# A change to a kernel

A Trainium2 kernel in Tile for eight cores. Each change is traced through the code before it is run; then its result is given, and at the end why.

## The inputs

From the reference program:

~~~python
D_MODEL = 1024
BATCH = 1
SEQ = 256
DEPTH = 2
HEAD_DIM = 64
FOX_HEADS = 8
SB_HEADS = 8
DIFF_HEADS = 4
DIFF_VDIM = 2 * HEAD_DIM
FOX_WIDTH = FOX_HEADS * HEAD_DIM
SB_WIDTH = SB_HEADS * HEAD_DIM
DIFF_QK_WIDTH = DIFF_HEADS * 2 * HEAD_DIM
DIFF_V_WIDTH = DIFF_HEADS * DIFF_VDIM
BRANCH_WIDTH = 512
N_BRANCHES = 3
Q_BLOCK = 128
FFN_DIM = 3584
N_EXPERTS = 8
TOP_K = 2
RMS_EPS = 1e-6
ALIBI_MAX_BIAS = 8.0
N_DENSE = (DEPTH + 1) // 2
N_MOE = DEPTH // 2
SPLIT_SIZES = (FOX_WIDTH, FOX_WIDTH, FOX_WIDTH, FOX_HEADS,
               SB_WIDTH, SB_WIDTH, SB_WIDTH,
               DIFF_QK_WIDTH, DIFF_QK_WIDTH, DIFF_V_WIDTH,
               N_BRANCHES * D_MODEL)
IN_DIM = sum(SPLIT_SIZES)
kernel_name = 'hybrid_fox_stickbreak_diffattn_moe_block'
_drawn_inputs = setup_float32
def setup_float32(seed: int = 0) -> dict:
    key = jax.random.key(0)
    ks = jax.random.split(key, 20)
    f32 = jnp.float32
    def nrm(k, shape, s):
        return jax.random.normal(k, shape, f32) * s
    return {
        'x': nrm(ks[0], (BATCH, SEQ, D_MODEL), 1.0),
        'c': nrm(ks[1], (BATCH, D_MODEL), 1.0),
        'w_ada': nrm(ks[2], (DEPTH, 2, D_MODEL, 3 * D_MODEL), D_MODEL ** -0.5),
        'b_ada': nrm(ks[3], (DEPTH, 2, 3 * D_MODEL), 0.01),
        'norm_g': 1.0 + nrm(ks[4], (DEPTH, 4, D_MODEL), 0.02),
        'w_in': nrm(ks[5], (DEPTH, D_MODEL, IN_DIM), D_MODEL ** -0.5),
        'fox_f_bias': 2.0 + nrm(ks[6], (DEPTH, FOX_HEADS), 0.5),
        'diff_lambda': nrm(ks[7], (DEPTH, 4, HEAD_DIM), 0.1),
        'diff_subln_g': 1.0 + nrm(ks[8], (DEPTH, DIFF_VDIM), 0.02),
        'w_branch': nrm(ks[9], (DEPTH, N_BRANCHES, BRANCH_WIDTH, D_MODEL), BRANCH_WIDTH ** -0.5),
        'w_out': nrm(ks[10], (DEPTH, D_MODEL, D_MODEL), D_MODEL ** -0.5),
        'ffn_w_gate': nrm(ks[11], (N_DENSE, D_MODEL, FFN_DIM), D_MODEL ** -0.5),
        'ffn_w_up': nrm(ks[12], (N_DENSE, D_MODEL, FFN_DIM), D_MODEL ** -0.5),
        'ffn_w_down': nrm(ks[13], (N_DENSE, FFN_DIM, D_MODEL), FFN_DIM ** -0.5),
        'moe_router': nrm(ks[14], (N_MOE, D_MODEL, N_EXPERTS), D_MODEL ** -0.5),
        'moe_w_gate': nrm(ks[15], (N_MOE, N_EXPERTS, D_MODEL, FFN_DIM), D_MODEL ** -0.5),
        'moe_w_up': nrm(ks[16], (N_MOE, N_EXPERTS, D_MODEL, FFN_DIM), D_MODEL ** -0.5),
        'moe_w_down': nrm(ks[17], (N_MOE, N_EXPERTS, FFN_DIM, D_MODEL), FFN_DIM ** -0.5),
    }
def setup_float32(seed=0):
    import zlib
    import numpy as np
    out = dict(_drawn_inputs(seed))
    spreads = {}
    factors = {}
    for name, (base, spread) in spreads.items():
        noise = np.random.default_rng([zlib.crc32(name.encode()), seed]).standard_normal(out[name].shape)
        drawn = base * np.exp(spread * noise) if base else spread * noise
        out[name] = __import__('jax').numpy.asarray(drawn.astype(out[name].dtype))
    for name, factor in factors.items():
        out[name] = (out[name] * factor).astype(out[name].dtype)
    return out
def setup_inputs():
    return {k: jnp.asarray(v).astype(jnp.bfloat16) for k, v in setup_float32(0).items()}
~~~

## The kernel

This version passes the check below. Parts that the changes do not touch are left out, as marked.

~~~python
import math
from concourse import mybir
import concourse.bass as bass
from concourse.masks import make_identity
BF = mybir.dt.bfloat16
HF = mybir.dt.float16
F32 = mybir.dt.float32
AF = mybir.ActivationFunctionType
OP = mybir.AluOpType
AX = mybir.AxisListType
C8 = ("core_a", "core_b", "hbm")
G = [list(range(8))]
# ... lines 13 to 18 stand in the diff
        "w_ada": (None, None, None, C8),
        "b_ada": (None, None, C8),
        "w_branch": (None, None, None, C8),
        "ffn_w_gate": (None, None, C8),
        "ffn_w_up": (None, None, C8),
        "ffn_w_down": (None, C8, None),
        "moe_w_gate": (None, None, None, C8),
        "moe_w_up": (None, None, None, C8),
        "moe_w_down": (None, None, C8, None),
    }
def kernel(tc, ins, outs):
# ... lines 30 to 35 left out
    def wload(o, i):
        n = 1
        for d in o.shape:
            n *= d
        cost = 2 * n * (2 if o.shape[-1] < 256 else 1) / 330e3
        ins_ = nc.sync.dma_start(out=o, in_=i)
        tot = cost
        for q in range(len(last) - 1, -1, -1):
            if tot + last[q][1] > LIMIT:
                tc.add_manual_dep(ins_.ins, last[q][0].ins.name,
                                  mybir.DependencyInfo(mybir.DependencyClass.Sync, mybir.DependencyReason.DATA), reason="pace")
                break
            tot += last[q][1]
        last.append((ins_, cost))
        return ins_
    def after(a, b):
        tc.add_manual_dep(a.ins, b.ins.name,
                          mybir.DependencyInfo(mybir.DependencyClass.NoSync, mybir.DependencyReason.DATA), reason="order")
    phase = {"load": None, "members": []}
    def act(*a, **k):
        ins_ = nc.scalar.activation(*a, **k)
        if phase["load"] is not None:
            after(ins_, phase["load"])
        phase["members"].append(ins_)
        return ins_
    def act_phase(load):
        ins_ = load()
        for m in phase["members"]:
            after(ins_, m)
        if phase["load"] is not None:
            after(ins_, phase["load"])
        phase["load"] = ins_
        phase["members"] = []
    def exp_phase():
        act_phase(lambda: nc.scalar.preload_act_table_set("natural_log_exp_and_others"))
    with tc.sbuf_pool(name="const", bufs=1) as cp, tc.sbuf_pool(name="wgt", bufs=1) as wp, \
            tc.sbuf_pool(name="act", bufs=1) as ap, tc.sbuf_pool(name="sm", bufs=1) as sp, \
            tc.psum_pool(name="ps", bufs=1) as pp:
        ident = cp.tile([128, 128], HF, name="ident")
        make_identity(nc, ident[:])
        identb = cp.tile([128, 128], BF, name="identb")
        make_identity(nc, identb[:])
        ones = cp.tile([128, 128], HF, name="ones")
        nc.vector.memset(ones[:], 1.0)
        cmask = cp.tile([128, 128], HF, name="cmask")
        nc.vector.memset(cmask[:], 0.0)
        nc.gpsimd.affine_select(out=cmask[:], in_=cmask[:], pattern=[[-1, 128]], compare_op=OP.is_ge, fill=NEG, base=0, channel_multiplier=1)
        smask = cp.tile([128, 128], HF, name="smask")
        nc.vector.memset(smask[:], 0.0)
        nc.gpsimd.affine_select(out=smask[:], in_=smask[:], pattern=[[1, 128]], compare_op=OP.is_gt, fill=NEG, base=0, channel_multiplier=-1)
        smul = cp.tile([128, 128], F32, name="smul")
        nc.vector.memset(smul[:], 1.0)
        nc.gpsimd.affine_select(out=smul[:], in_=smul[:], pattern=[[1, 128]], compare_op=OP.is_gt, fill=0.0, base=0, channel_multiplier=-1)
        ntri = cp.tile([128, 128], F32, name="ntri")
        nc.vector.memset(ntri[:], -1.0)
        nc.gpsimd.affine_select(out=ntri[:], in_=ntri[:], pattern=[[-1, 128]], compare_op=OP.is_ge, fill=0.0, base=0, channel_multiplier=1)
        none = cp.tile([128, 128], F32, name="none")
        nc.vector.memset(none[:], -1.0)
        ctri = cp.tile([128, 128], F32, name="ctri")
        nc.vector.memset(ctri[:], -1.0)
        nc.gpsimd.affine_select(out=ctri[:], in_=ctri[:], pattern=[[1, 128]], compare_op=OP.is_ge, fill=0.0, base=0, channel_multiplier=-1)
        big = cp.tile([128, 384], F32, name="big")
        nc.vector.memset(big[:], 0.0)
        nc.gpsimd.affine_select(out=big[:], in_=big[:], pattern=[[-1, 384]], compare_op=OP.is_ge, fill=NEG, base=128, channel_multiplier=1)
        sl = ap.tile([128, 4, 256], F32, name="sl", tag="oe")
        nc.gpsimd.iota(sl[:, 0, :], pattern=[[1, 256]], base=0, channel_multiplier=0, allow_small_or_imprecise_dtypes=True)
        for h in (3, 2, 1, 0):
            nc.vector.tensor_scalar_mul(sl[:, h, :], sl[:, 0, :], float(2.0 ** (-8.0 * (h + 1) / 4)))
        half = nc.vector.snap(pid_dve % 2)
# ... lines 105 to 110 stand in the diff
        nc.vector.memset(prow[:], 0.0)
        first = nc.scalar.dma_start(out=prow[0:8, :], in_=ins["c"].rearrange("o (k p) -> (o k) p", p=128))
        def slot(nm):
            return wp.tile([128, 12288], BF, name=nm, tag="big", bufs=5)
        wada = {}
        adas = slot("adas")
        def load_ada(l, h):
            t = adas[:, 3072 * (2 * l + h):3072 * (2 * l + h) + 3072].rearrange("p (k f) -> p k f", k=8)
            src = ins["w_ada"][l, h].rearrange("(k p) f -> p k f", p=128)
            for q in range(4):
                wload(t[:, 2 * q:2 * q + 2], src[:, 2 * q:2 * q + 2])
            wada[l, h] = t
        load_ada(0, 0)
        x_sb = ap.tile([128, 2, D], BF, name="x_sb", tag="yr")
        for t in range(2):
            wload(x_sb[:, t], ins["x"][0].rearrange("(t p) d -> p t d", p=128)[:, t])
        nc.scalar.dma_start(out=prow[8:72, :], in_=ins["norm_g"].rearrange("l n (k p) -> (l n k) p", p=128))
        first = nc.scalar.dma_start(out=prow[72:84, :], in_=ins["b_ada"].rearrange("l h (t p) -> (l h t) p", p=128))
        phase["members"].append(first)
        nc.scalar.dma_start(out=prow[84:86, :], in_=ins["diff_subln_g"][:, :])
        exp_phase()
        par = cp.tile([128, 128], F32, name="par")
        ppar = pp.tile([128, 1024], BF, name="ppar", tag="bank5")
        nc.tensor.transpose(ppar[:, 0:8], prow[0:8, :], identb[0:8, 0:8])
        c_sb = cp.tile([128, 8], F32, name="c_sb")
        nc.vector.tensor_copy(c_sb[:], ppar[:, 0:8])
        ppar2 = pp.tile([128, 1024], BF, name="ppar2", tag="bank6")
        nc.tensor.transpose(ppar2[:, 0:128], prow[:], identb[:])
        nc.vector.tensor_copy(par[:], ppar2[:, 0:128])
        gall = par[:, 8:72].rearrange("p (l n k) -> p l n k", l=2, n=4)
        bada = par[:, 72:84].rearrange("p (a t) -> p a t", t=3)
        subgf = par[:, 84:86]
        fb = cp.tile([128, 2], BF, name="fb")
        dlam = cp.tile([128, 2, 4, 64], BF, name="dlam")
# ... lines 145 to 150 stand in the diff
        nc.sync.dma_start(out=xo[:], in_=ins["x"][0, bass.ds(pid_sp * 32, 32), :])
        W = {}
        def load_mixer(l):
            wi = ins["w_in"][l].rearrange("(k p) f -> p k f", p=128)
            hdp = pid_sp // 2
            sl_ = slot(f"mix{l}")
            o = [0]
            def part(n, k):
                o[0] += n
                return sl_[:, o[0] - n:o[0]].rearrange("p (k f) -> p k f", k=k)
# ... lines 161 to 165 left out
            to = part(1024, 1)[:, 0, :]
            tf = part(8, 8)
            for j, b in enumerate([3080, 3592, 4104]):
                for q in range(2):
                    wload(t2[:, 4 * q:4 * q + 4, 128 * j:128 * j + 128], wi[:, 4 * q:4 * q + 4, bass.ds(hdp * 128 + b, 128)])
                if j == 0:
                    wload(tf, wi[:, :, bass.ds(pid_sp + 1536, 1)])
            for j, b in enumerate([0, 1544, 512, 2056, 1024, 2568]):
                wload(t1[:, :, 64 * j:64 * j + 64], wi[:, :, bass.ds(pid_sp * 64 + b, 64)])
            for j in range(3):
                for q in range(2):
                    wload(t3[:, 4 * q:4 * q + 4, 128 * j:128 * j + 128], wi[:, 4 * q:4 * q + 4, bass.ds(pid_sp * 128 + 4616 + 1024 * j, 128)])
            wload(tb[0:64], ins["w_branch"][l, 0].rearrange("(r p) f -> p r f", p=64))
            wload(tb[64:128], ins["w_branch"][l, 1].rearrange("(r p) f -> p r f", p=64))
# ... lines 180 to 186 stand in the diff
            u = usrc.rearrange("(k p) f -> p k f", p=128)
# ... lines 188 to 197 stand in the diff
            load_ada(l, h)
        cs = cp.tile([128, 8], F32, name="cs")
        act(cs[:], c_sb[:], AF.Exp, scale=-1.0)
        nc.vector.tensor_scalar_add(cs[:], cs[:], 1.0)
        nc.vector.reciprocal(cs[:], cs[:])
        nc.vector.tensor_tensor(cs[:], cs[:], c_sb[:], op=OP.mult)
        csil = cp.tile([128, 8, 2], HF, name="csil")
        nc.vector.tensor_copy(csil[:, :, 0], cs[:])
        nc.vector.tensor_tensor(csil[:, :, 1], cs[:], csil[:, :, 0], op=OP.subtract)
# ... lines 207 to 212 left out
        def ada(l, h):
            ps = pp.tile([128, 512], F32, name=f"ada{l}{h}", tag="bank7")
            ada_mm(ps, 0, l, h)
            r = cp.tile([128, 3], F32, name=f"adar{l}{h}")
            nc.vector.tensor_reduce(r[:], ps[:, 0:6].rearrange("p (t a) -> p t a", a=2), axis=AX.X, op=OP.add)
            return r
        def gather(dst, src, pattern, **kw):
            with tc.collective(replica_groups=G, shared_outs=[dst], sems=1) as cc:
                (r,) = cc.sems
                n = cc.remote_dma_broadcast_einops(dst, src, remote_sem=r, **{kw.get("kind", "repeat"): pattern})
                cc.wait_inc(r, n, acquire=[dst])
        ps = ada(0, 0)
        m0 = cp.tile([128, 3], F32, name="m0")
        nc.vector.tensor_tensor(m0[:], ps[:], bada[:, 0, :], op=OP.add)
        M0 = cp.tile([128, 24], F32, name="M0")
        gather(M0[:].rearrange("p (r t) -> p r t", t=3), m0[:], "R p t -> S p R t")
        mods[0, 0] = M0[:]
        def prep(l, h):
            m = mods[l, h]
            A = cp.tile([128, 8], F32, name=f"A{l}{h}")
            nc.vector.tensor_scalar_add(A[:], m[:, 8:16], 1.0)
            nc.vector.tensor_tensor(A[:], A[:], gall[:, l, 2 * h, :], op=OP.mult)
            GG = cp.tile([128, 8], F32, name=f"GG{l}{h}")
            nc.vector.tensor_tensor(GG[:], m[:, 16:24], gall[:, l, 2 * h + 1, :], op=OP.mult)
            return A, m[:, 0:8], GG
# ... lines 238 to 244 stand in the diff
        act(rs0[:], ss[:], AF.Ln, scale=1.0 / D, bias=eps[:])
        act(rs0[:], rs0[:], AF.Exp, scale=-0.5)
        for t in range(2):
            nc.vector.tensor_scalar_mul(xh[:, t, :], x_sb[:, t, :], rs0[:, t:t + 1])
        hT = ap.tile([128, 8, S], HF, name="hT0", tag="hev", bufs=2)
        A, B, _ = mp[0, 0]
        for k in range(8):
            pt = pp.tile([128, 1024], HF, name=f"xt{k}", tag=f"bank{k % 4}")
            for t in range(2):
                nc.tensor.transpose(pt[:, 128 * t:128 * t + 128], xh[:, t, 128 * k:128 * k + 128], ident[:])
            if k % 2 == 0:
                nc.vector.tensor_scalar(hT[:, k, :], pt[:, 0:256], A[:, k:k + 1], B[:, k:k + 1], op0=OP.mult, op1=OP.add)
            else:
                act(hT[:, k, :], pt[:, 0:256], AF.Identity, scale=A[:, k:k + 1], bias=B[:, k:k + 1])
        xT = cp.tile([128, 8, 32], F32, name="xT")
        pt = pp.tile([128, 1024], BF, name="xot", tag="bank4")
        for k in range(8):
            nc.tensor.transpose(pt[:, 32 * k:32 * k + 32], xo[:, 128 * k:128 * k + 128], identb[0:32, 0:32])
        nc.vector.tensor_copy(xT[:].rearrange("p k t -> p (k t)"), pt[:, 0:256])
        nlam = cp.tile([128, 2], F32, name="nlam")
        for l in range(2):
# ... lines 266 to 268 left out
            nc.vector.tensor_tensor(pr[:], dv[:, :, 0, :], dv[:, :, 1, :], op=OP.mult)
            s2 = sp.tile([128, 2], F32, name="s2")
            nc.vector.tensor_reduce(s2[:], pr[:], axis=AX.X, op=OP.add)
            act(s2[:], s2[:], AF.Exp)
            nc.vector.tensor_tensor(nlam[:, l:l + 1], s2[:, 1:2], s2[:, 0:1], op=OP.subtract)
            nc.vector.tensor_scalar_add(nlam[:, l:l + 1], nlam[:, l:l + 1], -lam_init)
        nfb = cp.tile([128, 2], F32, name="nfb")
        nc.vector.tensor_scalar_mul(nfb[:], fb[:], -1.0)
        msm = cp.tile([128, 3, 3], F32, name="msm")
        def later_mods():
            ps = pp.tile([128, 512], F32, name="adas", tag="bank7")
            for i, (l, h) in enumerate([(0, 1), (1, 0), (1, 1)]):
                ada_mm(ps, i, l, h)
            r = cp.tile([128, 9], F32, name="adarr")
            nc.vector.tensor_reduce(r[:], ps[:, 0:18].rearrange("p (t a) -> p t a", a=2), axis=AX.X, op=OP.add)
            nc.vector.tensor_tensor(msm[:].rearrange("p a t -> p (a t)"), r[:], bada[:, 1:4, :].rearrange("p a t -> p (a t)"), op=OP.add)
            MM = cp.tile([128, 8, 9], F32, name="MM")
            gather(MM[:], msm[:].rearrange("p a t -> p (a t)"), "R p t -> S p R t")
            M3 = cp.tile([128, 3, 24], F32, name="M3")
# ... lines 288 to 291 left out
        def rstd_of(src, name):
            sq = sp.tile([128, 8, 32], BF, name="sq", bufs=2)
            act(sq[:], src, AF.Square)
            st = pp.tile([128, 512], F32, name="st", tag="bank7")
            for k in range(8):
                nc.tensor.matmul(st[:, 0:32], ones[:], sq[:, k, :], start=(k == 0), stop=(k == 7))
            r = sp.tile([128, 32], F32, name="rstd")
            act(r[:], st[:, 0:32], AF.Ln, scale=1.0 / D, bias=eps[:])
            act(r[:], r[:], AF.Exp, scale=-0.5)
            return r
        def bk(v):
            return v.unsqueeze(2).broadcast_to([128, 8, 32])
        def bt(v):
            return v.unsqueeze(1).broadcast_to([128, 8, 32])
        def residual(yps, l, h):
            y3 = yps.rearrange("p (k t) -> p k t", t=32)
            yg = sp.tile([128, 8, 32], F32, name="yg")
            r = rstd_of(y3, "y")
# ... lines 310 to 316 stand in the diff
            nc.vector.tensor_tensor(xa[:], xT[:], bk(A[:]), op=OP.mult)
            nc.vector.tensor_tensor(xa[:], xa[:], bt(r[:]), op=OP.mult)
            hm = sp.tile([128, 8, 32], HF, name="hm")
# ... lines 320 to 326 stand in the diff
            return h[:, k, 128 * t:128 * t + 128] if len(h.shape) == 3 else h[:, 4 * t:4 * t + 4, k, :]
        def reduce_y(yacc, l, between=None):
            yb = ap.tile([128, 8, 8, 32], HF, name="yb")
            for i in range(4):
                eng = nc.vector.tensor_copy if i % 2 == 0 else nc.scalar.copy
                eng(yb[:].rearrange("p s k t -> p k s t")[:, 2 * i:2 * i + 2], yacc[i][:].rearrange("p (k s t) -> p k s t", k=2, t=32))
            yr = ap.tile([128, 8, 256], HF, name="yr")
            gather(yr[:], yb[:].rearrange("p s k t -> p s (k t)"), "R p S f -> S p R f", kind="rearrange")
            if between is not None:
                between()
            py = pp.tile([128, 512], F32, name="pyr", tag="bank6")
            for r in range(8):
                nc.tensor.matmul(py[:, 0:256], ident[:], yr[:, r, :], start=(r == 0), stop=(r == 7))
            return py
        def accs():
            return [pp.tile([128, 512], F32, name=f"yacc{i}", tag=f"bank{2 + i}") for i in range(4)]
        def mixer(l, hT):
            t1, t2, tf, t3, tb, tb2, to = W[l]
            lam_init = 0.8 - 0.6 * math.exp(-0.3 * l)
            def proj(lhs, b, name):
                p = pp.tile([128, 512], F32, name=name, tag=f"bank{b}")
                return p
            pd = pp.tile([128, 512], F32, name="pd", tag="bank2")
            for j in range(2):
                for k in range(8):
                    nc.tensor.matmul(pd[:, 256 * j:256 * j + 256], t2[:, k, 128 * j:128 * j + 128], hk(hT, k), start=(k == 0), stop=(k == 7))
            dq = sp.tile([128, 128], HF, name="dq")
            nc.vector.tensor_scalar_mul(dq[:], pd[:, bass.ds(half * 128, 128)], 0.125)
            dk = sp.tile([128, 256], HF, name="dk")
            nc.scalar.copy(dk[:], pd[:, 256:512])
            pq = pp.tile([128, 512], F32, name="pq", tag="bank0")
            for j in range(2):
                for k in range(8):
                    nc.tensor.matmul(pq[:, 256 * j:256 * j + 256], t1[:, k, 128 * j:128 * j + 128], hk(hT, k), start=(k == 0), stop=(k == 7))
            qT = sp.tile([128, 256], HF, name="qT")
            kT = sp.tile([128, 256], HF, name="kT")
            nc.vector.tensor_scalar_mul(qT[:], pq[:, 0:256], 0.125)
            nc.vector.tensor_copy(kT[:], pq[:, 256:512])
            pf = pp.tile([128, 512], F32, name="pf", tag="bank7")
            for t in range(2):
                for k in range(8):
                    nc.tensor.matmul(pf[:, t:t + 1], hkt(hT, k, t), tf[:, k, :], start=(k == 0), stop=(k == 7))
# ... lines 369 to 412 left out
            pde = sp.tile([128, 2, 256], F32, name="pde")
# ... lines 414 to 429 left out
            nc.vector.tensor_tensor(spz[:, 0:128], spz[:, 0:128], smul[:], op=OP.mult)
            nc.vector.tensor_tensor(spz[:, 256:384], spz[:, 256:384], smul[:], op=OP.mult)
            nc.tensor.matmul(pz[:, 0:256], ntri[:], spz[:, 0:256], start=False, stop=False, skip_group_check=True)
            nc.tensor.matmul(pz[:, 128:256], none[:], spz[:, 256:384], start=False, stop=False, skip_group_check=True)
            nc.tensor.matmul(pz[:, 256:384], ntri[:], spz[:, 256:384], start=False, stop=False, skip_group_check=True)
            nc.tensor.matmul(pz[:, 0:128], ident[:], smask[:], start=False, stop=False, skip_group_check=True)
            nc.tensor.matmul(pz[:, 256:384], ident[:], smask[:], start=False, stop=True, skip_group_check=True)
            ae = sp.tile([128, 384], HF, name="ae")
            act(ae[:], pz[:, 0:384], AF.Exp)
            pT = pp.tile([128, 1024], HF, name="pT", tag="bank0")
            nc.tensor.transpose(pT[:, 0:128], pe[:, 0:128], ident[:])
            nc.tensor.transpose(pT[:, 128:256], pe[:, 128:256], ident[:])
            nc.tensor.transpose(pT[:, 256:384], pe[:, 256:384], ident[:])
            nc.tensor.transpose(pT[:, 384:512], pdd[:, 0:128], ident[:])
            nc.tensor.transpose(pT[:, 512:640], pdd[:, 128:256], ident[:])
            eT = sp.tile([128, 640], HF, name="eT")
            nc.vector.tensor_copy(eT[:, 0:384], pT[:, 0:384])
            nc.vector.tensor_copy(eT[:, 384:640], pT[:, 384:640])
            po = pp.tile([128, 512], F32, name="po", tag="bank1")
            nc.tensor.matmul(po[0:64, 0:256], vv[:, 0, 0:64], eT[:, 0:256], start=True, stop=False, skip_group_check=True)
            nc.tensor.matmul(po[0:64, 128:256], vv[:, 1, 0:64], eT[:, 256:384], start=False, stop=True, skip_group_check=True)
            nc.tensor.matmul(po[64:128, 0:256], vv[:, 0, 64:128], ae[:, 0:256], start=True, stop=False, skip_group_check=True)
            nc.tensor.matmul(po[64:128, 128:256], vv[:, 1, 64:128], ae[:, 256:384], start=False, stop=True, skip_group_check=True)
            osl = sp.tile([128, 384], HF, name="osl")
            nc.vector.tensor_copy(osl[:, 0:256], po[:, 0:256])
            pod = pp.tile([128, 512], F32, name="pod", tag="bank2")
# ... lines 456 to 460 left out
            act(dss[:], dss[:], AF.Ln, scale=1.0 / 128, bias=eps[:])
            lastexp = act(dss[:], dss[:], AF.Exp, scale=-0.5)
            odn = sp.tile([128, 128], HF, name="odn")
            nc.vector.tensor_scalar_mul(odn[:], pod[:, 0:128], dss[:])
            pot = pp.tile([128, 1024], HF, name="pot", tag="bank3")
            nc.tensor.transpose(pot[:, 0:128], odn[:], ident[:])
            nc.vector.tensor_scalar(osl[:, 256:384], pot[:, 0:128], subgf[:, l:l + 1], 1.0 - lam_init, op0=OP.mult, op1=OP.mult)
            oe = ap.tile([128, 8, 384], HF, name="oe", tag="oe")
            gather(oe[:], osl[:], "R p f -> S p R f")
            pgs = [pp.tile([128, 512], F32, name="pgA", tag="bank6"), pp.tile([128, 512], F32, name="pgB", tag="bank5")]
            for n in range(3):
# ... lines 472 to 478 stand in the diff
            exp_phase()
            pb0 = pp.tile([128, 512], F32, name="pb0", tag="bank0")
            pb2 = pp.tile([128, 512], F32, name="pb2", tag="bank1")
            for r in range(8):
                nc.tensor.matmul(pb0[:, 0:256], tb[0:64, r, :], oe[0:64, r, 0:256], start=(r == 0), stop=(r == 7))
            pb1 = pp.tile([128, 512], F32, name="pb1", tag="bank4")
            for r in range(8):
# ... lines 486 to 492 stand in the diff
            nc.vector.tensor_tensor(mg[:, 0, :], mg[:, 0, :], mg[:, 1, :], op=OP.add)
            mb_ = sp.tile([128, 256], HF, name="mgb")
            nc.vector.tensor_tensor(mb_[:], mg[:, 0, :], mg[:, 2, :], op=OP.add)
            ya = accs()
            for j in range(8):
                nc.tensor.matmul(ya[j // 2][:, 256 * (j % 2):256 * (j % 2) + 256], to[:, 128 * j:128 * j + 128], mb_[:], start=True, stop=True)
            py = reduce_y(ya, l, later_mods if l == 0 else None)
            residual(py[:, 0:256], l, 0)
        pctri = cp.tile([128, 128], F32, name="pctri")
# ... lines 502 to 575 stand in the diff
        xb = sp.tile([128, 8, 32], BF, name="xb")
        nc.vector.tensor_copy(xb[:], xT[:])
        po = pp.tile([128, 1024], BF, name="pout", tag="bank0")
        for k in range(8):
            q = k // 2
            nc.tensor.transpose(po[32 * q:32 * q + 32, 128 * (k % 2):128 * (k % 2) + 128], xb[:, k, :], identb[:], tile_position=(0, 32 * q))
        ob = sp.tile([128, 256], BF, name="ob")
        nc.vector.tensor_copy(ob[:], po[:, 0:256])
        oall = ap.tile([128, 8, 256], BF, name="oall", tag="hev", bufs=2)
        gather(oall[:], ob[:], "R p f -> S p R f")
# ... lines 586 to 588 left out
~~~

## The check

Each version is built for the chip and then run in the instruction-level simulator with its race detector on. The run must end, and the outputs must be finite and agree with the reference within bounds. A version can fail by a data race, a semaphore race, a deadlock, NaN or inf, wrong values, a read of memory that it has not written, or a refusal by the build. The simulator fills memory that was never written with NaN and refuses most reads of bytes that still belong to an earlier tile. Tile gives a tile its slot at its first write; tiles of one tag take their slots in the order in which the code first writes them, while other ready work may be reordered; a deadlock over slots is found when the kernel is built.

## Change 1, to the kernel above

~~~diff
--- before.py
+++ after.py
@@ -13,6 +13,10 @@
 D = 1024
 S = 256
 NEG = -60000.0
+FT = [0, 128, 256, 320]
+I32 = mybir.dt.int32
+U32 = mybir.dt.uint32
+ET = mybir.EngineType
 def input_shard_spec():
     return {
         "w_out": (None, C8, None),
@@ -105,6 +109,15 @@
         hd = nc.vector.snap(pid_dve // 2)
         mb = cp.tile([128, 256], HF, name="mb")
         nc.vector.tensor_tensor(mb[:], big[:, bass.ds(128 - half * 128, 256)], sl[:].rearrange("p a b -> p (a b)")[:, bass.ds(hd * 256, 256)], op=OP.add)
+        tris = cp.tile([128, 128], HF, name="tris")
+        nc.vector.memset(tris[:], 1.0)
+        nc.gpsimd.affine_select(out=tris[:], in_=tris[:], pattern=[[1, 128]], compare_op=OP.is_gt, fill=0.0, base=0, channel_multiplier=-1)
+        iota = cp.tile([128, 512], HF, name="iota")
+        nc.gpsimd.iota(iota[:], pattern=[[1, 512]], base=1, channel_multiplier=0, allow_small_or_imprecise_dtypes=True)
+        iota8 = cp.tile([128, 8], F32, name="iota8")
+        nc.gpsimd.iota(iota8[:], pattern=[[1, 8]], base=0, channel_multiplier=0, allow_small_or_imprecise_dtypes=True)
+        identf = cp.tile([8, 8], F32, name="identf")
+        nc.vector.tensor_copy(identf[:], ident[0:8, 0:8])
         eps = cp.tile([128, 1], F32, name="eps")
         nc.vector.memset(eps[:], 1e-6)
         prow = cp.tile([128, 128], BF, name="prow")
@@ -145,6 +158,8 @@
         nc.scalar.dma_start(out=dlam[:], in_=ins["diff_lambda"].rearrange("l a b -> (l a b)").unsqueeze(0).broadcast_to([128, 512]).rearrange("p (l a b) -> p l a b", l=2, a=4))
         rout = cp.tile([128, 8, 8], BF, name="rout")
         nc.scalar.dma_start(out=rout[:], in_=ins["moe_router"][0].rearrange("(k p) e -> p k e", p=128))
+        rout32 = cp.tile([128, 8, 8], F32, name="rout32")
+        nc.vector.tensor_copy(rout32[:], rout[:])
         for l in range(2):
             nc.sync.dma_start(out=fb[:, l:l + 1], in_=ins["fox_f_bias"][l, bass.ds(pid_sp, 1)].unsqueeze(0).broadcast_to([128, 1]))
         xo = cp.tile([32, D], BF, name="xo")
@@ -180,7 +195,7 @@
             wload(tb2, ins["w_branch"][l, 2].rearrange("(r p) f -> p r f", p=128))
             wload(to, ins["w_out"][l])
             W[l] = (t1, t2, tf, t3, tb, tb2, to)
-        def load_ffn(gsrc, usrc, dsrc, nm):
+        def load_ffn(gsrc, usrc, dsrc, nm, clear=False):
             sl_ = slot(f"ffn{nm}")
             t = sl_[:, 0:7168].rearrange("p (k j f) -> p k j f", k=8, j=2)
             g = gsrc.rearrange("(k p) f -> p k f", p=128)
@@ -188,10 +203,13 @@
             for q in range(4):
                 wload(t[:, 2 * q:2 * q + 2, 0, :], g[:, 2 * q:2 * q + 2, :])
                 wload(t[:, 2 * q:2 * q + 2, 1, :], u[:, 2 * q:2 * q + 2, :])
-            d = sl_[0:112, 7168:7168 + 4096].rearrange("p (k f) -> p k f", k=4)
-            ds_ = dsrc.rearrange("(k p) f -> p k f", p=112)
-            for q in range(4):
+            d = sl_[:, 7168:7168 + 4096].rearrange("p (k f) -> p k f", k=4)
+            if clear:
+                nc.vector.memset(d[0:64, 3, :], 0.0)
+            ds_ = dsrc[0:384].rearrange("(k p) f -> p k f", p=128)
+            for q in range(3):
                 wload(d[:, q:q + 1, :], ds_[:, q:q + 1, :])
+            wload(d[64:128, 3, :], dsrc[384:448, :])
             return t, d
         load_mixer(0)
         for (l, h) in [(0, 1), (1, 0), (1, 1)]:
@@ -238,7 +256,7 @@
         mp = {(0, 0): prep(0, 0)}
         ss = cp.tile([128, 2], F32, name="ss")
         rs0 = cp.tile([128, 2], F32, name="rs0")
-        junk = ap.tile([128, D], F32, name="junk", tag="cb")
+        junk = ap.tile([128, D], F32, name="junk", tag="P")
         xh = ap.tile([128, 2, D], HF, name="xh", tag="yb")
         for t in range(2):
             act(junk[:], x_sb[:, t, :], AF.Square, accum_out=ss[:, t:t + 1])
@@ -310,7 +328,7 @@
             nc.vector.tensor_tensor(yg[:], y3, bk(mp[l, h][2][:]), op=OP.mult)
             nc.vector.tensor_tensor(yg[:], yg[:], bt(r[:]), op=OP.mult)
             nc.vector.tensor_tensor(xT[:], xT[:], yg[:], op=OP.add)
-        def norm_gather(l, h, f32out=None):
+        def norm_gather(l, h, router=False):
             A, B, _ = mp[l, h]
             r = rstd_of(xT[:], "x")
             xa = sp.tile([128, 8, 32], F32, name="xa")
@@ -320,7 +338,18 @@
             nc.vector.tensor_tensor(hm[:], xa[:], bk(B), op=OP.add)
             ev = ap.tile([128, 8, S], HF, name="hev", tag="hev", bufs=2)
             gather(ev[:].rearrange("p k (r t) -> p k r t", t=32), hm[:], "R p k t -> S p k R t")
-            return ev
+            if not router:
+                return ev
+            hm32 = sp.tile([128, 8, 32], F32, name="hm32", tag="yg")
+            nc.vector.tensor_tensor(hm32[:], xa[:], bk(B), op=OP.add)
+            pl = pp.tile([128, 512], F32, name="pl", tag="bank3")
+            for k in range(8):
+                nc.tensor.matmul(pl[0:8, 0:32], rout32[:, k, :], hm32[:, k, :], start=(k == 0), stop=(k == 7))
+            lgo = sp.tile([8, 32], F32, name="lgo")
+            nc.vector.tensor_copy(lgo[:], pl[0:8, 0:32])
+            lga = sp.tile([8, 8, 32], F32, name="lga")
+            gather(lga[:], lgo[:], "R p t -> S p R t")
+            return ev, lga
         def hk(h, k):
             return h[:, k, :] if len(h.shape) == 3 else h[:, :, k, :]
         def hkt(h, k, t):
@@ -472,7 +501,8 @@
                 dst = pgs[n // 2][:, 256 * (n % 2):256 * (n % 2) + 256]
                 for k in range(8):
                     nc.tensor.matmul(dst, t3[:, k, 128 * n:128 * n + 128], hk(hT, k), start=(k == 0), stop=(k == 7))
-            gs = sp.tile([128, 768], F32, name="gs", bufs=1)
+            gm = ap.tile([128, 1536], F32, name="gm", tag="gm")
+            gs = gm[:, 0:768]
             act_phase(lambda: nc.scalar.preload_act_table(AF.Sigmoid))
             act(gs[:, 0:512], pgs[0][:], AF.Sigmoid)
             act(gs[:, 512:768], pgs[1][:, 0:256], AF.Sigmoid)
@@ -486,7 +516,7 @@
                 nc.tensor.matmul(pb1[:, 0:256], tb[64:128, r, :], oe[64:128, r, 0:256], start=(r == 0), stop=(r == 7))
             for h4 in range(4):
                 nc.tensor.matmul(pb2[:, 0:256], tb2[:, h4, :], oe[:, 2 * h4:2 * h4 + 2, 256:384], start=(h4 == 0), stop=(h4 == 3))
-            mg = sp.tile([128, 3, 256], F32, name="mg", bufs=1)
+            mg = gm[:, 768:1536].rearrange("p (a b) -> p a b", a=3)
             nc.vector.tensor_tensor(mg[:, 0, :], pb0[:, 0:256], gs[:, 0:256], op=OP.mult)
             nc.vector.tensor_tensor(mg[:, 1, :], pb1[:, 0:256], gs[:, 256:512], op=OP.mult)
             nc.vector.tensor_tensor(mg[:, 2, :], pb2[:, 0:256], gs[:, 512:768], op=OP.mult)
@@ -502,74 +532,207 @@
         nc.vector.tensor_scalar_mul(pctri[:], ctri[:], -1.0)
         pone = cp.tile([128, 128], F32, name="pone")
         nc.vector.memset(pone[:], 1.0)
-        ffnw = load_ffn(ins["ffn_w_gate"][0], ins["ffn_w_up"][0], ins["ffn_w_down"][0], "f")
+        ffnw = load_ffn(ins["ffn_w_gate"][0], ins["ffn_w_up"][0], ins["ffn_w_down"][0], "f", clear=True)
         mixer(0, hT)
         load_mixer(1)
-        moew = [load_ffn(ins["moe_w_gate"][0, e], ins["moe_w_up"][0, e], ins["moe_w_down"][0, e], f"m{e}") for e in range(8)]
-        def gateup(hh, wt, comb=None, down=None):
-            at = ap.tile([112, 4, S], HF, name="at", tag="at", bufs=2)
-            for f in range(4):
-                pg = pp.tile([128, 512], F32, name="pgu", tag=f"bank{f % 2}")
-                for j in range(2):
-                    for k in range(8):
-                        nc.tensor.matmul(pg[0:112, 256 * j:256 * j + 256], wt[:, k, j, 112 * f:112 * f + 112], hk(hh, k), start=(k == 0), stop=(k == 7))
-                sg = sp.tile([112, 256], F32, name="sg", bufs=2)
-                act(sg[:], pg[0:112, 0:256], AF.Silu)
-                if comb is not None:
-                    nc.vector.tensor_tensor(sg[:], sg[:], comb, op=OP.mult)
-                nc.vector.tensor_tensor(at[:, f, :], sg[:], pg[0:112, 256:512], op=OP.mult)
-                if down is not None and f > 0:
-                    down(at, f - 1)
-            if down is not None:
-                down(at, 3)
-            return at
+        moew = [load_ffn(ins["moe_w_gate"][0, e], ins["moe_w_up"][0, e], ins["moe_w_down"][0, e], f"m{e}", clear=e == 0) for e in range(8)]
         hh = norm_gather(0, 1)
         act_phase(lambda: nc.scalar.preload_act_table(AF.Silu))
         ya = accs()
-        def down_of(wd, first, final):
-            def down(at, f):
-                for j in range(8):
-                    nc.tensor.matmul(ya[j // 2][:, 256 * (j % 2):256 * (j % 2) + 256], wd[:, f, 128 * j:128 * j + 128], at[:, f, :],
-                                     start=(first and f == 0 and j % 2 == 0), stop=(final and f == 3), skip_group_check=True)
-            return down
-        gateup(hh, ffnw[0], down=down_of(ffnw[1], True, True))
+        at = ap.tile([128, 4, S], HF, name="at", tag="at")
+        wt, wd = ffnw
+        def fdown(f):
+            p0 = 64 if f == 3 else 0
+            for j in range(8):
+                nc.tensor.matmul(ya[j // 2][:, 256 * (j % 2):256 * (j % 2) + 256], wd[p0:128, f, 128 * j:128 * j + 128], at[p0:128, f, :],
+                                 start=(f == 0 and j % 2 == 0), stop=(f == 3), skip_group_check=True)
+        for f in range(4):
+            pg = pp.tile([128, 512], F32, name="pgu", tag=f"bank{f % 2}")
+            for j in range(2):
+                for k in range(8):
+                    nc.tensor.matmul(pg[:, 256 * j:256 * j + 256], wt[:, k, j, FT[f]:FT[f] + 128], hk(hh, k), start=(k == 0), stop=(k == 7))
+            sg = sp.tile([128, 256], F32, name="sg", bufs=2)
+            act(sg[:], pg[:, 0:256], AF.Silu)
+            nc.vector.tensor_tensor(at[:, f, :], sg[:], pg[:, 256:512], op=OP.mult)
+            if f > 0:
+                fdown(f - 1)
+        fdown(3)
         exp_phase()
         py = reduce_y(ya, 0)
         residual(py[:, 0:256], 0, 1)
         hT = norm_gather(1, 0)
         mixer(1, hT)
-        hh = norm_gather(1, 1)
-        pr_ = pp.tile([128, 512], F32, name="prt", tag="bank7")
+        hh, lga = norm_gather(1, 1, router=True)
+        PE, ACT, DVE = nc.tensor, nc.scalar, nc.vector
+        gu = [pp.tile([128, 512], F32, name=f"gu{i}", tag=f"bank{i}") for i in range(2)]
+        sgs = [ap.tile([128, 256], BF, name=f"sgs{i}") for i in range(2)]
+        ats = [ap.tile([128, 256], BF, name=f"ats{i}") for i in range(5)]
+        for i in range(2):
+            nc.vector.memset(gu[i][:], 0.0)
+            nc.vector.memset(sgs[i][:], 0.0)
+            nc.vector.memset(ats[3 + i][:], 0.0)
+        for e in range(1, 5):
+            nc.gpsimd.memset(moew[e][1][0:64, 3, :], 0.0)
+        hTok = ap.tile([128, 2, D], HF, name="hTok", tag="yr")
         for t in range(2):
+            ptk = pp.tile([128, 1024], HF, name="ptk", tag=f"bank{6 + t}")
             for k in range(8):
-                nc.tensor.matmul(pr_[:, 8 * t:8 * t + 8], hkt(hh, k, t), rout[:, k, :], start=(k == 0), stop=(k == 7))
+                nc.tensor.transpose(ptk[:, 128 * k:128 * k + 128], hh[:, k, 128 * t:128 * t + 128], ident[:])
+            for q in range(2):
+                (nc.vector.tensor_copy if q == 0 else nc.scalar.copy)(hTok[:, t, 512 * q:512 * q + 512], ptk[:, 512 * q:512 * q + 512])
+        prt = pp.tile([128, 512], F32, name="prt", tag="bank2")
+        lgf = lga[:].rearrange("p r t -> p (r t)")
+        for t in range(2):
+            nc.tensor.transpose(prt[:, 8 * t:8 * t + 8], lgf[:, 128 * t:128 * t + 128], identf[:])
         lg = sp.tile([128, 2, 8], F32, name="lg")
-        nc.vector.tensor_copy(lg[:].rearrange("p a b -> p (a b)"), pr_[:, 0:16])
-        comb = sp.tile([128, 2, 8], HF, name="comb")
+        nc.vector.tensor_copy(lg[:].rearrange("p a b -> p (a b)"), prt[:, 0:16])
+        m8 = sp.tile([128, 2, 8], F32, name="m8")
+        mi = sp.tile([128, 2, 8], U32, name="mi")
         for t in range(2):
-            m8 = sp.tile([128, 8], F32, name="m8")
-            nc.vector.max(m8[:], lg[:, t, :])
-            nm = sp.tile([128, 1], F32, name="nm")
-            nc.vector.tensor_scalar_mul(nm[:], m8[:, 0:1], -1.0)
-            e8 = sp.tile([128, 8], F32, name="e8")
-            act(e8[:], lg[:, t, :], AF.Exp, bias=nm[:])
-            e2 = sp.tile([128, 1], F32, name="e2")
-            act(e2[:], m8[:, 1:2], AF.Exp, bias=nm[:])
-            nc.vector.tensor_scalar_add(e2[:], e2[:], 1.0)
-            nc.vector.reciprocal(e2[:], e2[:])
-            mk = sp.tile([128, 8], F32, name="mk")
-            nc.vector.tensor_scalar(mk[:], lg[:, t, :], m8[:, 1:2], e2[:], op0=OP.is_ge, op1=OP.mult)
-            nc.vector.tensor_tensor(comb[:, t, :], e8[:], mk[:], op=OP.mult)
-        cb = ap.tile([128, 8, 256], HF, name="cb", tag="cb")
+            nc.vector.max(m8[:, t, :], lg[:, t, :])
+            nc.vector.max_index(mi[:, t, :], m8[:, t, :], lg[:, t, :])
+        mf = sp.tile([128, 2, 2], F32, name="mf")
+        nc.vector.tensor_copy(mf[:], mi[:, :, 0:2])
+        iob = iota8[:].unsqueeze(1).broadcast_to([128, 2, 8])
+        isk = [sp.tile([128, 2, 8], HF, name=f"is{a}") for a in range(2)]
+        for a in range(2):
+            nc.vector.tensor_tensor(isk[a][:], iob, mf[:, :, a:a + 1].broadcast_to([128, 2, 8]), op=OP.is_equal)
+        mk = sp.tile([128, 2, 8], HF, name="mk")
+        nc.vector.tensor_tensor(mk[:], isk[0][:], isk[1][:], op=OP.add)
+        pos = pp.tile([128, 512], F32, name="pos", tag="bank3")
+        mk2 = mk[:].rearrange("p a b -> p (a b)")
+        nc.tensor.matmul(pos[:, 16:24], ones[:], mk[:, 0, :], start=True, stop=False, skip_group_check=True)
+        nc.tensor.matmul(pos[:, 16:24], ones[:], mk[:, 1, :], start=False, stop=False, skip_group_check=True)
+        nc.tensor.matmul(pos[:, 0:16], tris[:], mk2, start=False, stop=False, skip_group_check=True)
+        nc.tensor.matmul(pos[:, 8:16], ones[:], mk[:, 0, :], start=False, stop=True, skip_group_check=True)
+        ci = sp.tile([1, 8], I32, name="ci")
+        nc.vector.tensor_scalar_max(ci[:], pos[0:1, 16:24], 1.0)
+        slot1 = sp.tile([128, 2, 8], F32, name="slot1")
+        nc.vector.scalar_tensor_tensor(slot1[:].rearrange("p a b -> p (a b)"), pos[:, 0:16], 1.0, mk2, op0=OP.add, op1=OP.mult)
+        why = "at most 256 tokens choose an expert"
+        _, cnt = nc.values_load_multi_w_load_instructions(ci[0:1, :], engines=[ET.PE, ET.Activation, ET.DVE], min_val=1, max_val=256, skip_runtime_bounds_check_because=why)
+        P = ap.tile([128, 8, 2, 256], BF, name="P", tag="P")
+        def onehot(e):
+            for t in range(2):
+                nc.vector.tensor_scalar(P[:, e, t, :], iota[:, 0:256], slot1[:, t, e:e + 1], None, op0=OP.is_equal)
+        onehot(0)
+        mpe, mac, mdv = [], [], []
         for e in range(8):
-            pc = pp.tile([128, 512], F32, name="pc", tag="bank7")
+            mpe.append(PE.move_shape([PE.shape_register(e)], [[(1, cnt[e])]]))
+            mac.append(ACT.move_shape([ACT.shape_register(e), ACT.shape_register(8 + e)], [[(1, cnt[e])], [(1, cnt[e]), (256, 2)]]))
+            mdv.append(DVE.move_shape([DVE.shape_register(e)], [[(1, cnt[e]), (256, 2)]]))
+        def dmm(e, o, w, r, **k):
+            g = PE.shape_register(e)
+            after(nc.tensor.matmul(o.shape_from_register(g), w, r.shape_from_register(g), skip_group_check=True, **k), mpe[e])
+        hTg = {}
+        def gather_e(e, h_):
+            if h_ == 0:
+                hTg[e] = ap.tile([128, 8, 256], BF, name="hTg", tag="hTg", bufs=2)
+            for q in range(2):
+                gp = pp.tile([128, 512], F32, name="gp", tag=f"bank{6 + q}")
+                k0 = 4 * h_ + 2 * q
+                for c in range(2):
+                    for t in range(2):
+                        dmm(e, gp[:, 256 * c:256 * c + 256], hTok[:, t, 128 * (k0 + c):128 * (k0 + c) + 128], P[:, e, t, :],
+                            start=(c == 0 and t == 0), stop=(t == 1))
+                o = hTg[e][:, k0:k0 + 2, :]
+                i_ = gp[:].rearrange("p (a b) -> p a b", a=2)
+                if q == 0:
+                    g = DVE.shape_register(e)
+                    after(nc.vector.tensor_copy(o.shape_from_register(g), i_.shape_from_register(g)), mdv[e])
+                else:
+                    g = ACT.shape_register(8 + e)
+                    after(nc.scalar.activation(o.shape_from_register(g), i_.shape_from_register(g), AF.Copy), mac[e])
+        gather_e(0, 0)
+        gather_e(0, 1)
+        z2 = sp.tile([128, 2], F32, name="z2")
+        nc.vector.tensor_tensor(z2[:], m8[:, :, 1], m8[:, :, 0], op=OP.subtract)
+        act(z2[:], z2[:], AF.Exp)
+        act_phase(lambda: nc.scalar.preload_act_table(AF.Silu))
+        w12 = sp.tile([128, 2, 2], F32, name="w12")
+        wd_ = sp.tile([128, 2], F32, name="wden")
+        nc.vector.tensor_scalar_add(wd_[:], z2[:], 1.0)
+        nc.vector.reciprocal(w12[:, 0, :], wd_[:])
+        nc.vector.tensor_tensor(w12[:, 1, :], w12[:, 0, :], z2[:], op=OP.mult)
+        ca = sp.tile([128, 16], F32, name="ca")
+        cb = sp.tile([128, 16], F32, name="cbb")
+        nc.vector.memset(ca[:, 0:8], 0.0)
+        nc.vector.memset(cb[:, 0:8], 0.0)
+        nc.vector.tensor_copy(ca[:, 8:16], pos[:, 16:24])
+        nc.vector.tensor_tensor(cb[:, 8:16], ca[:, 8:16], ca[:, 7:15], op=OP.add)
+        nc.vector.tensor_tensor(ca[:, 8:16], cb[:, 8:16], cb[:, 6:14], op=OP.add)
+        nc.vector.tensor_tensor(cb[:, 8:16], ca[:, 8:16], ca[:, 4:12], op=OP.add)
+        oi = sp.tile([1, 8], I32, name="oi")
+        nc.vector.tensor_scalar_min(oi[:], cb[0:1, 7:15], 512.0)
+        _, off = nc.values_load_multi_w_load_instructions(oi[0:1, :], engines=[ET.Activation, ET.DVE], min_val=0, max_val=512, skip_runtime_bounds_check_because="clamped to 512 above")
+        pse = sp.tile([128, 2, 8], F32, name="pse")
+        nc.vector.scalar_tensor_tensor(pse[:], pos[:, 0:16].rearrange("p (a b) -> p a b", a=2), 1.0, cb[:, 7:15].unsqueeze(1).broadcast_to([128, 2, 8]), op0=OP.add, op1=OP.add)
+        ps12 = sp.tile([128, 2, 2], F32, name="ps12")
+        for a in range(2):
+            pm = sp.tile([128, 2, 8], F32, name="pm")
+            nc.vector.tensor_tensor(pm[:], pse[:], isk[a][:], op=OP.mult)
+            nc.vector.tensor_reduce(ps12[:, a, :], pm[:], axis=AX.X, op=OP.add)
+        for e in range(1, 8):
+            onehot(e)
+        Cmb = ap.tile([128, 4, 256], HF, name="Cmb", tag="hev", bufs=2)
+        def combine_matrix():
+            pcs = pp.tile([128, 1024], HF, name="pcs", tag="bank6")
             for t in range(2):
-                nc.tensor.matmul(pc[:, 128 * t:128 * t + 128], comb[:, t, e:e + 1].broadcast_to([128, 128]), ident[:], start=True, stop=True)
-            nc.scalar.copy(cb[:, e, :], pc[:, 0:256])
-        act_phase(lambda: nc.scalar.preload_act_table(AF.Silu))
+                pc = sp.tile([128, 2, 512], HF, name="pc", tag="pde")
+                for a in range(2):
+                    nc.vector.tensor_scalar(pc[:, a, :], iota[:], ps12[:, a, t:t + 1], w12[:, a, t:t + 1], op0=OP.is_equal, op1=OP.mult)
+                nc.vector.tensor_tensor(pc[:, 0, :], pc[:, 0, :], pc[:, 1, :], op=OP.add)
+                for s_ in range(4):
+                    nc.tensor.transpose(pcs[:, 256 * s_ + 128 * t:256 * s_ + 128 * t + 128], pc[:, 0, 128 * s_:128 * s_ + 128], ident[:])
+            nc.scalar.copy(Cmb[:].rearrange("p a b -> p (a b)"), pcs[:])
+        yT = [ap.tile([128, 4, 768], HF, name=f"yT{i}", tag=["oe", "gm"][i]) for i in range(2)]
         ya = accs()
-        for e in range(8):
-            gateup(hh, moew[e][0], comb=cb[0:112, e, :], down=down_of(moew[e][1], e == 0, e == 7))
+        def gateup(e, f):
+            i = (4 * e + f) % 2
+            for j in range(2):
+                for k in range(8):
+                    dmm(e, gu[i][:, 256 * j:256 * j + 256], moew[e][0][:, k, j, FT[f]:FT[f] + 128], hTg[e][:, k, :], start=(k == 0), stop=(k == 7))
+            g = ACT.shape_register(e)
+            after(act(sgs[i][:].shape_from_register(g), gu[i][:, 0:256].shape_from_register(g), AF.Silu), mac[e])
+            p0 = 64 if f == 3 else 0
+            o = ats[3 + e % 2] if f == 3 else ats[f]
+            nc.vector.tensor_tensor(o[p0:128, :], sgs[i][p0:128, :], gu[i][p0:128, 256:512], op=OP.mult)
+        def down(e, f):
+            r = ats[3 + e % 2] if f == 3 else ats[f]
+            for j in range(8):
+                dmm(e, ya[j // 2][:, 256 * (j % 2):256 * (j % 2) + 256], moew[e][1][:, f, 128 * j:128 * j + 128], r[:],
+                    start=(f == 0 and j % 2 == 0), stop=(f == 3))
+            if f == 3:
+                for q in range(4):
+                    o = yT[q // 2][:, 2 * (q % 2):2 * (q % 2) + 2, bass.ds(off[e], 256)]
+                    (nc.vector.tensor_copy if q < 2 else nc.scalar.copy)(o, ya[q][:].rearrange("p (a b) -> p a b", a=2))
+        for q in range(4):
+            nc.vector.memset(ya[q][:], 0.0)
+        for i in range(32):
+            e, f = divmod(i, 4)
+            gateup(e, f)
+            if e < 7 and f in (1, 2):
+                gather_e(e + 1, f - 1)
+            if i == 7:
+                combine_matrix()
+            if i in (8, 12, 16):
+                nc.gpsimd.memset(moew[5 + i // 4 - 2][1][0:64, 3, :], 0.0)
+            if i >= 2:
+                down(*divmod(i - 2, 4))
+        down(7, 2)
+        down(7, 3)
+        ya = accs()
+        yS = ap.tile([128, 4, D], HF, name="yS", tag="P")
+        for s_ in range(4):
+            pt = pp.tile([128, 1024], HF, name="yst", tag=f"bank{[0, 1, 6, 7][s_]}")
+            for j in range(8):
+                nc.tensor.transpose(pt[:, 128 * j:128 * j + 128], yT[j // 4][:, j % 4, 128 * s_:128 * s_ + 128], ident[:])
+            for q in range(2):
+                (nc.vector.tensor_copy if q == 0 else nc.scalar.copy)(yS[:, s_, 512 * q:512 * q + 512], pt[:, 512 * q:512 * q + 512])
+        for s_ in range(4):
+            for j in range(8):
+                nc.tensor.matmul(ya[j // 2][:, 256 * (j % 2):256 * (j % 2) + 256], yS[:, s_, 128 * j:128 * j + 128], Cmb[:, s_, :],
+                                 start=(s_ == 0 and j % 2 == 0), stop=(s_ == 3), skip_group_check=True)
         exp_phase()
         py = reduce_y(ya, 1)
         residual(py[:, 0:256], 1, 1)
~~~

### Trace

1. Hunks in order.
- Constants: `FT`, dtype names, `ET`.
- `cp` gains `tris`, `iota` (1..512, fp16), `iota8`, `identf` and `rout32`.
- `load_ffn`: `d` becomes 128 rows by 4, with rows 384:448 placed in partitions 64:128 of index 3; `clear` zeroes rows 0:64 there.
- `junk` moves to tag `P`; `norm_gather` can return gathered fp32 logits `lga`, using tag `yg` and bank3.
- `gs` and `mg` become halves of `gm`.
- The dense FFN uses four 128-wide tiles through `FT`.
- The MoE becomes routed: one-hot `P`, register counts `cnt` and offsets `off`, `hTg`, `gu`, `sgs`, `ats`, `yT`, `Cmb`, `yS`, banks 0 to 7.

2. Dense tiles. A core's FFN shard is 448 wide (7168 = 8·2·448). `FT` gives 0:128, 128:256, 256:384 and 320:448. At f=3, rows 0:64 repeat columns 320:384. Does the sum count them twice? `p0 = 64 if f == 3 else 0` takes only partitions 64:128, which are columns 384:448, and `wload(d[64:128, 3, :], dsrc[384:448, :])` puts the matching rows there. Each column is counted once.

3. Dense accumulation. `start=(f == 0 and j % 2 == 0)` clears the whole bank. At f=0, j=1 finds clear bits and overwrites; f=1..3 add. Can the K=64 row tile collide with other writes to its bank? Every f=3 matmul uses the same rows 64:128, and the f=2 matmul covers all rows, so it overlaps them. Within this accumulation, no two disjoint row tiles write one bank; its matmuls then complete in program order, as the Trainium skill's TensorE page states.

4. Weight slots. Tag `big` has 5 buffers, first written in the order adas, mix0, f, mix1, m0, then m1 on adas, m2 on mix0, m3 on f, m4 on mix1, m5 on m0, m6 on m1, m7 on m2. Rows 0:64 of index 3 are read by the K=128 `down`. Who writes them? m0 is covered by `clear=e == 0`, in a fresh slot; m1 to m4 by `for e in range(1, 5)`; at i=8, 12, 16 the index `5 + i // 4 - 2` gives 5, 6, 7. m5 needs m0's last read, `down(0,3)` at i=5, before i=8. m6 needs `down(1,3)` at i=9, before 12; m7 needs i=13, before 16. All eight are zeroed before their f=3 read, with no cycle.

5. Router. `hm32` has the shape of `yg`, whose residual use has ended. `pl[0:8, 0:32]` uses fp32 on both operands, K=128. `lga` [8, r, t] flattens to token 32r+t, the same order as `hev`. `identf` is [8,8] fp32 and the transpose output is fp32, matching its input. `pl`, `pos` and `ya[1]` follow each other on bank3, each after the former's reads in code order.

6. Positions. `tris[k,i]` is 1 for i>k, so the matmul counts earlier tokens. The first `pos` matmul clears the bank; 16:24 then accumulates the second half; 0:16 overwrites clear columns; 8:16 adds the first half's totals. `slot1` is position+1, or 0 when not chosen, and `iota` starts at 1, so 0 never matches. fp16 holds integers to 512 exactly.

7. Prefix sums. `ca[:,0:8]` and `cb[:,0:8]` are zero; shifts 1, 2, 4 (`ca[:, 7:15]`, `cb[:, 6:14]`, `ca[:, 4:12]`) give inclusive sums in `cb[:, 8:16]`. Thus `cb[:, 7:15]` is the exclusive sum. Counts are clamped to at least 1 only in `ci`; offsets use unclamped counts, so an empty expert shifts nothing.

8. Dynamic gather for e=0. `gp` c=0,t=0 starts, c=1,t=0 overwrites on cleared bits, t=1 adds. The copy uses shape (1,cnt),(256,2), fitting the 256-column pitch of both `gp` and `hTg`. ACT uses registers e and 8+e for its two shapes, DVE and PE one each; no register is reloaded, and `after` puts each user behind its load. The encoding of `move_shape` is not shown and is left there.

9. Are columns beyond cnt read unwritten? `hTg` is read only through the PE shape. The product reads `sgs[i]` and `gu[i]` over all 256 columns; both were set by `nc.vector.memset(gu[i][:], 0.0)` and `nc.vector.memset(sgs[i][:], 0.0)`, so the tail is zero or finite old data. `ats[3+i]` rows 0:64 stay zero from their memset; `ats[0..2]` are written whole.

10. Loop trips. i=0: `gateup(0,0)` alone. i=2: `gateup(0,2)`, `gather_e(1,1)`, `down(0,0)`. i=5: `gateup(1,1)` rewrites `ats[1]`, last read by `down(0,1)` at i=3; `down(0,3)` uses `ats[3]` while `gateup(1,3)` at i=7 uses `ats[4]`. i=31: `gateup(7,3)`, `down(7,1)`, followed by (7,2) and (7,3). `hTg` with 2 buffers: e+1's tile replaces e-1's, whose last read was `gateup(e-1,3)`. At i=7, `pcs` takes bank6 after `gather_e(2,1)` at i=6.

11. Output packing. `ya` is zeroed first, so the full-width copy at f=3 sees written data. Each expert writes 256 columns at `off[e]`, at most 512+256 = 768, the tile's width. Does an earlier expert's tail survive? Expert e+1 writes at `off[e]+cnt`, later on the same engine for the same `yT` (DVE for yT[0], ACT for yT[1]), and the shared tile is tracked. The last write reaches at least 512, since the final count is at most 256; `yS` reads columns 0 to 511 only.

12. Could overlapping `yT` writes race? They are accesses of one tile, which Tile orders, and each tile has a single writer engine. The q<2 and q≥2 copies read different banks. That access stays ordered.

13. Combine. `ps12` is position+1+offset, and `iota` spans 1..512. The weights 1/(1+z) and z/(1+z) equal the removed formula. `pc` as [2,512] fp16 is 2048 bytes, the size of `pde`. `pcs` index 256s+128t fits `Cmb[:, s, token]`. `yT[j//4][:, j%4]` agrees with q=j//2.

14. Operand rules. `scalar_tensor_tensor` on `pos` has one PSUM input; so does the SwiGLU product, with all operands at partition 64 at f=3. GpSimd touches SBUF only. Mixed fp16/bf16 matmuls are legal in shape.

15. Tags. `gm` 6144 bytes, `yT[0]` 6144 in `oe`, `yS` 8192 in `P`, `hTok` 4096 in `yr`, each after its earlier user. `hev` alternates two slots: `Cmb` takes hT's after mixer 1, `oall` the routed input's. The large additions are `hTg` 8192, `P` +4096, `ats` and `sgs` 3584, less one `at` buffer of 2048. Weights hold 122880 and the printed `ap` tags about 50 KB, but parts of `sp` are left out, so the total cannot be formed.

16. Weighing. No printed line shows an unwritten read, unordered access or wrong index. Rounding of `hTg`, `sgs` and `ats` to bf16 costs some accuracy, at the inputs' own precision. The riskiest access is the register-offset write into `yT`, closed by the 512 clamp, the width 768 and expert order. Residual risk lies in space and register details. The forecast is that the check is met.

Verdict before the run: it passes the check (chance of passing: 77 in 100).

### Result

The version passed the check.

## Why change 1 passed

A near version read memory that it had not written, or went out of bounds:

~~~text
concourse.bass_interp.WorkerFailure: Worker process crashed during simulation: 1 (exit code 1), 2 (exit code 1), 3 (exit code 1), 4 (exit code 1), 5 (exit code 1), 6 (exit code 1), 7 (exit code 1), 8 (exit code 1)
Worker 1 raised RuntimeError: Attempt to read data for sbuf tensor ffnm1_814 (id: 99) accessed memory that's potentially conflicting with
- adas_173 (line 127, id: 24)
(The other workers' errors are in this exception's `raised`, and on stderr.)
~~~

From that version to this one:

~~~diff
--- before.py
+++ after.py
@@ -572,4 +572,6 @@
             nc.vector.memset(sgs[i][:], 0.0)
             nc.vector.memset(ats[3 + i][:], 0.0)
+        for e in range(1, 5):
+            nc.gpsimd.memset(moew[e][1][0:64, 3, :], 0.0)
         hTok = ap.tile([128, 2, D], HF, name="hTok", tag="yr")
         for t in range(2):
@@ -714,4 +716,6 @@
             if i == 7:
                 combine_matrix()
+            if i in (8, 12, 16):
+                nc.gpsimd.memset(moew[5 + i // 4 - 2][1][0:64, 3, :], 0.0)
             if i >= 2:
                 down(*divmod(i - 2, 4))
~~~

The change widens expert weight tile index 3 to 128 partitions, but the loads fill only half of it: `wload(d[64:128, 3, :], dsrc[384:448, :])`. At f=3, `down` reads all 128 rows through `moew[e][1][:, f, 128 * j:128 * j + 128]`, so rows 0:64 need a writer in every expert tile. The dense path avoids the read with `p0 = 64 if f == 3 else 0`.

For m0, `clear=e == 0` supplies it. For m1 to m4 it is `nc.gpsimd.memset(moew[e][1][0:64, 3, :], 0.0)` under `for e in range(1, 5)`. For m5 to m7 it is the memset at `i in (8, 12, 16)`, where `5 + i // 4 - 2` gives 5, 6 and 7.

The near version differs only by lacking those two memset groups. Its message names `ffnm1` against `adas`: with `bufs=5`, the slots go to adas, mix0, f, mix1 and m0, so m1 reuses adas's slot and its unwritten rows still hold adas bytes. Likely m2 to m7 would be refused in the same way, not run. Zero rows in `ats[3 + i]` do not help, because the checker refuses the read itself. The rule comes from the check's text and the message.

The trace in hindsight. The forecast was right. Step 4 decided it: it asked who writes rows 0:64 of index 3, listed slot reuse (m1 on adas, as the near version's message shows), and closed all eight experts with the right trips: `down(0,3)` at i=5, `down(1,3)` at i=9, `down(2,3)` at i=13. Step 16 ranked the `yT` offset write as riskiest, while the near run points to the weight rows of step 4. The pass settles for this simulator run the register shapes left open in step 8 and the space total of step 15, which rested on left-out parts of `sp`; it settles nothing about the chip.

To carry over. When a change widens a tile in a reused slot but its loads fill only part of it, check that every tile, including each later one in the rotation, has a writer for the remaining rows before a full-height read, even if the other operand is zero there.
